# A change to a kernel

A Trainium2 kernel in raw Bass for eight cores. Each change is traced through the code before it is run; then its result is given, and at the end why.

## The inputs

From the reference program:

~~~python
D_MODEL = 2048
BATCH = 1
SEQ = 512
DEPTH = 1
GRID_W = 64
CTX_LEN = 256
EPS = 1e-6
NEG_INF = -1e30
NA_HEADS = 16
NA_HEAD_DIM = 64
NA_WIDTH = NA_HEADS * NA_HEAD_DIM
NA_WIN_H = 8
NA_WIN_W = 16
NA_QBLOCK_W = 16
NA_BAND_W = NA_QBLOCK_W + NA_WIN_W
NA_SCALE = NA_HEAD_DIM ** -0.5
MLA_HEADS = 8
MLA_NOPE_DIM = 128
MLA_ROPE_DIM = 64
MLA_V_DIM = 128
MLA_WIDTH = MLA_HEADS * MLA_V_DIM
MLA_Q_RANK = 768
MLA_KV_RANK = 512
MLA_Q_BLOCK = 128
MLA_SCALE = (MLA_NOPE_DIM + MLA_ROPE_DIM) ** -0.5
ROPE_THETA = 10000.0
PEER_HEADS = 8
PEER_N_KEYS = 128
PEER_N_EXPERTS = PEER_N_KEYS * PEER_N_KEYS
PEER_KEY_DIM = 256
PEER_TOPK = 16
PEER_TOKEN_BLOCK = 128
IN_SPLITS = (NA_WIDTH, NA_WIDTH, NA_WIDTH, MLA_Q_RANK, MLA_KV_RANK, MLA_ROPE_DIM, D_MODEL, D_MODEL)
IN_COLS = sum(IN_SPLITS)
kernel_name = 'hybrid_natten_mla_peer_dit_block'
_drawn_inputs = setup_inputs
def setup_inputs(seed: int = 0) -> dict:
    key = jax.random.key(seed)
    ks = jax.random.split(key, 24)
    f32 = jnp.float32
    L = DEPTH
    def nrm(k, shape, scale):
        return jax.random.normal(k, shape, f32) * scale
    def gain(k, shape):
        return 1.0 + 0.1 * jax.random.normal(k, shape, f32)
    return {
        'x': nrm(ks[0], (BATCH, SEQ, D_MODEL), 1.0),
        'c': nrm(ks[1], (BATCH, D_MODEL), 1.0),
        'ctx': nrm(ks[2], (BATCH, CTX_LEN, D_MODEL), 1.0),
        'c_ctx': nrm(ks[3], (D_MODEL,), 1.0),
        'w_ada': nrm(ks[4], (L, D_MODEL, 6 * D_MODEL), 0.5 * D_MODEL ** -0.5),
        'b_ada': nrm(ks[5], (L, 6 * D_MODEL), 0.01),
        'g_pre_mix': gain(ks[6], (L, D_MODEL)),
        'g_post_mix': gain(ks[7], (L, D_MODEL)),
        'g_pre_ffn': gain(ks[8], (L, D_MODEL)),
        'g_post_ffn': gain(ks[9], (L, D_MODEL)),
        'w_in': nrm(ks[10], (L, D_MODEL, IN_COLS), D_MODEL ** -0.5),
        'na_rpb': nrm(ks[11], (L, NA_HEADS, 2 * NA_WIN_H - 1, 2 * NA_WIN_W - 1), 0.1),
        'mla_g_q': gain(ks[12], (L, MLA_Q_RANK)),
        'mla_w_q_b': nrm(ks[13], (L, MLA_Q_RANK, MLA_HEADS * (MLA_NOPE_DIM + MLA_ROPE_DIM)), MLA_Q_RANK ** -0.5),
        'mla_g_kv': gain(ks[14], (L, MLA_KV_RANK)),
        'mla_w_kv_b': nrm(ks[15], (L, MLA_KV_RANK, MLA_HEADS * (MLA_NOPE_DIM + MLA_V_DIM)), MLA_KV_RANK ** -0.5),
        'w_branch_a': nrm(ks[16], (L, NA_WIDTH, D_MODEL), NA_WIDTH ** -0.5),
        'w_branch_b': nrm(ks[17], (L, MLA_WIDTH, D_MODEL), MLA_WIDTH ** -0.5),
        'w_out': nrm(ks[18], (L, D_MODEL, D_MODEL), D_MODEL ** -0.5),
        'peer_w_query': nrm(ks[19], (L, D_MODEL, PEER_HEADS * PEER_KEY_DIM), D_MODEL ** -0.5),
        'peer_subkeys': nrm(ks[20], (L, PEER_HEADS, 2, PEER_N_KEYS, PEER_KEY_DIM // 2), (PEER_KEY_DIM // 2) ** -0.5),
        'peer_u': nrm(ks[21], (L, PEER_N_EXPERTS, D_MODEL), D_MODEL ** -0.5),
        'peer_v': nrm(ks[22], (L, PEER_N_EXPERTS, D_MODEL), (PEER_HEADS * PEER_TOPK) ** -0.5),
    }
def setup_inputs(seed=0):
    import zlib
    import numpy as np
    out = dict(_drawn_inputs(seed))
    spreads = {}
    factors = {}
    for name, (base, spread) in spreads.items():
        noise = np.random.default_rng([zlib.crc32(name.encode()), seed]).standard_normal(out[name].shape)
        drawn = base * np.exp(spread * noise) if base else spread * noise
        out[name] = jnp.asarray(drawn.astype(out[name].dtype))
    for name, factor in factors.items():
        out[name] = (out[name] * factor).astype(out[name].dtype)
    return out
~~~

## The kernel

This version passes the check below. Parts that the changes do not touch are left out, as marked.

~~~python
import numpy as np
import concourse.bass as bass
from concourse import mybir
F32 = mybir.dt.float32
F32R = mybir.dt.float32r
U32 = mybir.dt.uint32
ALU = mybir.AluOpType
ACT = mybir.ActivationFunctionType
AX = mybir.AxisListType
NCORES = 8
P = 128
D = 2048
KD = D // P
OWN = 64
ROWS, GRID_W = 8, 64
COLS = GRID_W // NCORES
BAND = 24 * ROWS
CTX = 256
NKV = BAND + CTX
T = 512
TC = T + CTX
NCH = TC // P
EPS = 1e-6
MLA_SCALE = float((128 + 64) ** -0.5)
NA_SCALE = 0.125
RANK = 512
NRC = RANK // P
QRANK = 768
PAIRS = 8
MPAIRS = 4
NEXP = 16384
GT2_DVE = 8
GT2_EARLY, GT2_MID = 2, 3
GT2_UNITS = (KD - GT2_DVE) // 2
W_SLOTS = 3
SLOT = 4096
MOD_GROUPS = 4
UNITS = [("ada1", i) for i in range(8)]
for i in range(4):
    UNITS += [("ada1", 8 + 2 * i), ("ada1", 9 + 2 * i), ("ckv", i)]
UNITS += [("ckv", i) for i in range(4, 8)] + [("kpe", 0)]
UNITS += [("ka", 0), ("ka", 1), ("ka", 2), ("ka", 3), ("ka", 4)]
UNITS += [("qa", 0), ("ka", 5), ("qa", 1), ("ka", 6), ("qa", 2), ("ka", 7), ("qa", 3)]
UNITS += [("va", 0), ("cq", 0), ("va", 1), ("cq", 1), ("va", 2), ("cq", 2), ("va", 3), ("cq", 3)]
UNITS += [("va", 4), ("gate", 0), ("gate", 1), ("va", 5), ("qb", 0), ("qb", 1)]
UNITS += [("va", 6), ("qb", 2), ("gate", 2), ("va", 7), ("gate", 3)]
NA_GATES = dict(zip((0, 2, 3, 4, 5, 6, 7, 8), range(4, 12)))
ML_UNITS = [("gate", 12), ("gate", 13), ("gate", 14), ("gate", 15), ("wa", 0), ("wa", 1)]
UNITS += [("gate", i) for i in NA_GATES.values()] + [("wkn", 0)] + ML_UNITS + [("wv", 0)]
UNITS += [("wb", 0), ("wb", 1), ("wa", 2), ("wa", 3), ("wb", 2), ("wb", 3)]
UNITS += [("wo", i) for i in range(8)] + [("wq", i) for i in range(8)] + [("gt2", i) for i in range(GT2_UNITS)]
AT = {u: n for n, u in enumerate(UNITS)}
SIZE = {"ada1": 4096, "ckv": 1024, "kpe": 1024, "ka": 2048, "va": 2048, "qa": 4096, "cq": 3072, "gate": 4096,
        "qb": 3072, "wkn": 4096, "wv": 4096, "wa": 4096, "wb": 4096, "wo": 4096, "wq": 4096, "gt2": 4096}
ADA2 = 48
ADA2_EARLY = 16
ADA2_FROM = 15
A_SLOTS = 2
N_VEC = 58
VEC_B, VEC_PRE, VEC_GQ, VEC_GKV = 0, 32, 48, 54
U_SLOTS = V_SLOTS = 7
GT2_AT = 8
BATCH = 2
BC_SLOTS = 2
K_BANKS = (7, 0)
GATE_BANKS = (7, 4, 7, 4)
ABS_BANKS = (0, 6, 3, 5)
BRANCH_BANKS = ((4, 1), (0, 7))
def build(nc, a):
    m = {}
    def region(at, *spec):
        for name, shape, dt in spec:
            n = (4 * int(np.prod(shape[1:])) + 31) // 32 * 32
            m[name] = nc.alloc_sbuf_tensor_at(name, shape, dt, offset=at)
            at += n
        assert at <= nc.sbuf_usable_end, (spec[0][0], at, nc.sbuf_usable_end)
        return at
    fixed = region(16512,
                   ("ident", [P, P], F32), ("ones", [P, P], F32), ("halves", [P, P], F32),
                   ("iota", [P, 16], F32), ("vecs", [P, N_VEC], F32), ("cvec", [P, 2 * KD], F32), ("csig", [P, 2 * KD], F32),
                   ("csilu", [P, 2 * KD + 32], F32), ("c1", [P, KD], F32), ("mod1", [P, 32, 2], F32), ("scale1", [P, KD, 2], F32),
                   ("eps", [P, 1], F32), ("ckv_ss", [P, 8], F32), ("ckv_root", [P, 8], F32), ("ckv_rs", [P, 8], F32),
                   ("ss", [P, 8], F32), ("root", [P, 8], F32), ("rs", [P, 8], F32),
                   ("nmax", [P, 16], F32), ("nraw", [P, 4], F32), ("rsum", [P, 16], F32), ("rinv", [P, 16], F32),
                   ("own_rope", [P, 2, 32], F32), ("key_rope", [P, 2, NCH, 32], F32),
                   ("h_own", [P, KD, OWN], F32))
    ring = fixed
    a_at = region(ring, ("w", [P, W_SLOTS, SLOT], F32))
    acc_at = region(a_at, ("a_raw", [P, A_SLOTS, D], F32))
    ckv_at = region(acc_at, ("acc", [P, 3, D], F32))
    kv_at = region(ckv_at, ("ckv_tok", [P, NCH, RANK], F32), ("ckvT", [P, NRC, TC], F32), ("kpT", [P, TC], F32))
    x_at = region(kv_at, ("kT", [P, PAIRS, NKV], F32), ("val", [P, 3, 1024], F32), ("val_end", [P, 2, 256], F32))
    rest_at = region(x_at, ("x_kv", [P, KD, NKV], F32))
    region(rest_at, ("x_rest", [P, KD, TC - NKV], F32))
    region(kv_at, ("sq", [P, 2, TC], F32), ("xsum", [P, TC], F32), ("xroot", [P, TC], F32), ("xrs", [P, TC], F32),
           ("mrow", [P, 256], F32))
    region(kv_at + 4 * PAIRS * NKV, ("kpe", [P, NCH, 64], F32), ("kpe_t", [P, NCH, 2, 32], F32))
    region(rest_at, ("qz", [P, PAIRS, 2, OWN], F32), ("qa_sb", [P, 512], F32), ("cqn", [P, 384], F32), ("cqT", [P, 6, OWN], F32),
           ("qn", [P, 512], F32), ("qnT", [P, MPAIRS, P], F32), ("qpe", [P, MPAIRS, 64], F32),
           ("qpe_t", [P, 2, MPAIRS, 32], F32), ("qpT", [P, MPAIRS, P], F32))
    vec_at = region(x_at, ("oaT", [P, PAIRS, OWN], F32), ("obT", [P, 8, OWN], F32), ("sg", [P, 2, 2, 512], F32))
    assert rest_at >= region(vec_at, ("bias", [P, PAIRS, BAND], F32), ("mask", [P, BAND], F32), ("na_p", [P, 2, NKV], F32),
                             ("na_pT", [P, 2, 4, P], F32))
    region(kv_at, ("q_abs", [P, MPAIRS, NRC, P], F32), ("ml_p", [P, 2, TC], F32), ("ml_pT", [P, 2, NCH, P], F32),
           ("olat", [P, 2, NRC, P], F32))
    row_at = region(vec_at, ("g1", [P, 2, 512], F32), ("scale2", [P, 2, 512], F32), ("gate2", [P, 2, 512], F32),
                    ("xo", [P, 2, 512], F32), ("shift2", [P, 2, 512], F32))
    sel_at = region(row_at, ("gt2_rows", [P, 512], F32))
    region(vec_at + 4 * 4096, ("out", [P, 2, 512], F32))
    region(kv_at, ("y", [P, 2, 512], F32), ("yT", [P, KD, OWN], F32), ("zn", [P, 2, 512], F32), ("x1", [P, 2, 512], F32),
           ("h2", [P, 2, 512], F32), ("h2T", [P, KD, OWN], F32))
    pq_at = kv_at + 6 * 4096
    region(ckv_at, ("subk", [P, 16, P], F32), ("q_sb", [P, 2, 512], F32), ("qT", [P, 8, P], F32), ("sc", [P, 8, P], F32),
           ("cand", [P, 2, 256], F32), ("cand2", [P, 4, P], F32), ("cand3", [P, 2, 256], F32))
    region(x_at,
           ("topv", [P, 4, 16], F32), ("topi", [P, 4, 16], U32), ("topf", [P, 4, 16], F32),
           ("tv", [P, 2, 16], F32), ("tpos", [P, 2, 16], U32), ("tab", [P, 2, 2, 16], U32), ("tabf", [P, 2, 2, 16], F32),
           ("eq", [P, 2, 2, 16, 16], F32), ("eqk", [P, 2, 2, 16, 16], F32), ("pick", [P, 2, 2, 16], F32),
           ("te", [P, 4, 16], F32), ("tex", [P, 4, 16], F32), ("tsum", [P, 4], F32), ("tinv", [P, 4], F32))
    region(sel_at, ("sel_i", [P, MPAIRS, 16], F32), ("sel_g", [P, MPAIRS, 16], F32), ("idx", [P, OWN], U32),
           ("gateT", [P, OWN], F32), ("dots", [P, OWN, 2], F32), ("dsum", [P, OWN], F32), ("eact", [P, OWN], F32),
           ("ident_r", [P, P], F32R))
    region(pq_at, ("h2_hi", [P, 2, 512], F32R))
    region(kv_at, ("h2_lo", [P, 2, 512], F32R))
    assert region(x_at, ("wz", [P, OWN, OWN], F32)) <= vec_at + 4096
    n_late = (ckv_at - a_at) // 8192
    slots_at = [a_at + 8192 * i for i in range(n_late)] + [ckv_at + 8192 * i for i in range(3)] + [ring + 8192 * i for i in range(6)]
    assert len(slots_at) >= U_SLOTS + V_SLOTS
    N_EARLY = (n_late + 3) // 2
    for i in range(U_SLOTS):
# ... lines 131 to 134 left out
    M = type("M", (), m)
    ps = nc.alloc_psum_tensor("ps", [P, 8, 512], F32)
# ... lines 137 to 139 left out
    unit_done = sem("unit_done")
# ... lines 141 to 143 left out
    (c_ld, const_ld, x_ld, acc_zero, acc_ld, a_used, g2_ld, g2_used, na_ld, c_stage_ld, subk_ld, out_st) = (sem(n) for n in (
        "c_loaded", "consts_loaded", "x_loaded", "sums_cleared", "sums_seeded", "ada2_added", "gate2_loaded", "gate2_added",
        "na_inputs_loaded", "late_inputs_loaded", "subkeys_loaded", "out_stored"))
# ... lines 147 to 168 left out
    (q_ok, pq_t, qT_ok, sc_mm, sc_ok, tk, te_ok, tex_ok, sel_ok, sel_t, idx_ok, gateT_ok, wz_zero, ident_r_ok, bc, dot_ok,
     dsum_ok, gelu_ok, wz_ok, pv_ok, f_sq, f_n, out_ok) = (sem(n) for n in (
         "query_copied", "query_transposed", "queryT_ready", "key_scores", "key_scores_copied", "topk_step", "top_scores_ready",
         "top_exp_ready", "choice_ready", "choice_transposed", "expert_rows_ready", "expert_gates_ready", "weights_cleared",
         "ident_r_ready", "h2_rows_spread", "dots_ready", "dots_added", "gelu_ready", "weights_ready", "rows_added", "ffn_squares",
         "ffn_normed", "out_ready"))
    def done(unit, i):
        return AT[unit, i] + 1
    half = lambda h: slice(OWN * h, OWN * h + OWN)
    def parts(k):
        return (M.x_kv[:, k, 0:BAND], 0), (M.x_kv[:, k, BAND:NKV], 1), (M.x_rest[:, k, :], 0)
    with nc.Block() as block:
        @block.sync
        def _(sp):
            sp.dma_start(M.cvec[:, :], a["cvec"]).then_inc(c_ld, 16)
            sp.dma_start(M.x_kv[:, :, :], a["xT"][:, :, 0:NKV]).then_inc(x_ld, 16)
            sp.dma_start(M.x_rest[:, :, :], a["xT"][:, :, NKV:TC]).then_inc(x_ld, 16)
            for name in ("ident", "ones", "halves", "iota", "vecs", "own_rope", "key_rope"):
                sp.dma_start(m[name][:], a[name]).then_inc(const_ld, 16)
            for n, (name, i) in enumerate(UNITS):
                if n >= W_SLOTS:
                    sp.wait_ge(unit_done, n - W_SLOTS + 1)
                size = SIZE[name]
                sp.dma_start(M.w[:, n % W_SLOTS, 0:size], a[name][i]).then_inc(w_ld[n % W_SLOTS], 16)
                if (name, i) == ("wa", 1):
                    sp.wait_ge(ml_s, MPAIRS)
                    for t in ("g1", "scale2", "gate2", "xo"):
                        sp.dma_start(m[t][:, :, :], a[t]).then_inc(c_stage_ld, 16)
                    sp.dma_start(M.gt2_rows[:, :], a["b_gt2"]).then_inc(c_stage_ld, 16)
                if (name, i) == ("wb", 1):
                    sp.wait_ge(ml_pv, MPAIRS)
                    sp.dma_start(M.subk[:, :, :], a["subk"]).then_inc(subk_ld, 16)
            sp.wait_ge(out_ok, 1)
            sp.dma_start(a["out"], M.out[:, :, :]).then_inc(out_st, 16)
            sp.wait_ge(out_st, 16)
        @block.gpsimd
        def _(pool):
            pool.memset(M.acc[:, :, :], 0.0).then_inc(acc_zero, 1)
            pool.wait_ge(acc_zero, 1)
            pool.dma_start(M.acc[0:1, :, :].rearrange("p s n -> p (s n)"), a["b_ada2"]).then_inc(acc_ld, 16)
            pool.wait_ge(unit_done, done("ada1", ADA2_FROM))
            for u in range(ADA2):
                if u >= A_SLOTS:
                    pool.wait_ge(a_used, u - A_SLOTS + 1)
                pool.dma_start(M.a_raw[:, u % A_SLOTS, :], a["ada2"][u]).then_inc(a_ld[u % A_SLOTS], 16)
            pool.wait_ge(unit_done, done("kpe", 0))
            pool.memset(M.qz[:, :, :, :], 0.0).then_inc(qz_zero, 1)
            pool.wait_ge(a_used, ADA2)
            for u in range(GT2_DVE):
                if u:
                    pool.wait_ge(g2_used, u)
                pool.dma_start(M.a_raw[:, 0, :], a["gt2_dve"][u]).then_inc(g2_ld, 16)
            def gather(t, slots, ld, src):
                pool.indirect_dma_start(slots[t % len(slots)][:, :], None, a[src],
                                        bass.IndirectOffsetOnAxis(ap=M.idx[:, t:t + 1], axis=0)
                                        ).then_inc(ld[t % len(slots)], 16)
            pool.wait_ge(idx_ok, 1)
            for t in range(OWN + 2):
                if t == N_EARLY:
                    pool.wait_ge(unit_done, done("gt2", GT2_UNITS - 1))
                if t < OWN:
                    if t >= U_SLOTS:
                        pool.wait_ge(dot_ok, 2 * (t - U_SLOTS) + 2)
                    gather(t, u_slot, u_ld, "peer_u")
                if t >= 2:
                    if t - 2 >= V_SLOTS:
                        pool.wait_ge(pv_ok, t - 2 - V_SLOTS + 1)
                    gather(t - 2, v_slot, v_ld, "peer_v")
        @block.scalar
        def _(act):
# ... lines 239 to 241 left out
            for k in range(KD):
                if k >= 2:
                    act.wait_ge(sq_sum, k)
                act.activation(M.sq[:, k % 2, 0:NKV], M.x_kv[:, k, :], ACT.Square)
                act.activation(M.sq[:, k % 2, NKV:TC], M.x_rest[:, k, :], ACT.Square).then_inc(sq_ok, 1)
            act.wait_ge(ss_ok, 1)
            act.wait_ge(eps_ok, 1)
            act.activation(M.xroot[:, :], psf[:, 1024:1024 + TC], ACT.Sqrt, bias=M.eps[:, 0:1], scale=1.0 / D).then_inc(xroot_ok, 1)
            for g in range(MOD_GROUPS):
                act.wait_ge(unit_done, done("ada1", 4 * g + 3))
                if g:
                    act.wait_ge(cols_ok, g)
                act.activation(M.mrow[:, :], ps[:, 7, 0:256], ACT.Copy).then_inc(rows_ok, 1)
                act.wait_ge(scale1_ok, g + 1)
                for k in (4 * g + 1, 4 * g + 3):
# ... lines 257 to 260 left out
                    last.then_inc(h_odd, 1)
            act.wait_ge(unit_done, done("ckv", 7))
            for c in range(NCH):
                act.activation(M.ckv_tok[:, c, :], ps[:, c, :], ACT.Square, accum_out=M.ckv_ss[:, c:c + 1]).then_inc(ckv_sq, 1)
# ... lines 265 to 270 left out
            def k_copy(b):
                act.wait_ge(unit_done, done("ka", b))
                act.activation(M.kT[:, b, :], ps[:, K_BANKS[b % 2], 0:NKV], ACT.Copy).then_inc(k_ok, 1)
            def ckvT_copy(r):
                act.wait_ge(ckv_t, r + 1)
                b = 1 + 2 * (r % 2)
                act.activation(M.ckvT[:, r, :], psf[:, 512 * b:512 * b + TC], ACT.Copy,
                               scale=M.vecs[:, VEC_GKV + r:VEC_GKV + r + 1]).then_inc(ckvT_ok, 1)
# ... lines 279 to 285 left out
            act.wait_ge(kp_t, 1)
            act.activation(M.kpT[0:64, :], psf[0:64, 2560:2560 + TC], ACT.Copy).then_inc(kpT_ok, 1)
            for b in range(3, PAIRS):
                k_copy(b)
            def v_copy(g):
                act.wait_ge(unit_done, done("va", 4 * g + 3))
                act.activation(M.val[:, :, 512 * g:512 * g + 512], ps[:, 1:4, :], ACT.Copy)
                act.activation(M.val_end[:, g, :], ps[:, 4, 0:256], ACT.Copy).then_inc(v_ok, 1)
            act.wait_ge(unit_done, done("qa", 3))
            act.activation(M.qa_sb[:, :], ps[:, 5, :], ACT.Copy).then_inc(qa_ok, 1)
            act.wait_ge(qa_t, 1)
            act.wait_ge(qz_zero, 1)
            for p in range(2):
                z = half(p)
                last = act.activation(M.qz[z, :, p, :].rearrange("p (h c) t -> p h c t", h=2),
                                      ps[z, 0, :].rearrange("p (c h t) -> p h c t", h=2, t=OWN), ACT.Copy, scale=NA_SCALE)
            last.then_inc(qz_ok, 1)
            v_copy(0)
            act.wait_ge(unit_done, done("cq", 3))
            act.activation(M.cqn[:, :], ps[:, 6, 0:384], ACT.Square, accum_out=M.ss[:, 0:1]).then_inc(cq_sq, 1)
            act.wait_ge(ssum_mm, 1)
            act.activation(M.root[:, 0:1], ps[:, 5, 0:1], ACT.Sqrt, bias=M.eps[:, 0:1], scale=1.0 / QRANK).then_inc(root_ok, 1)
            act.wait_ge(rs_ok, 1)
            act.activation(M.cqn[:, :], ps[:, 6, 0:384], ACT.Copy, scale=M.rs[:, 0:1]).then_inc(cqn_ok, 1)
            act.wait_ge(unit_done, done("qb", 2))
            act.activation(M.qn[:, :], ps[:, 5, :], ACT.Copy).then_inc(qb_ok, 1)
            v_copy(1)
            act.dma_start(M.bias[:, :, :], a["bias"]).then_inc(na_ld, 16)
            act.dma_start(M.mask[:, :], a["mask"]).then_inc(na_ld, 16)
            def gate_copy(b):
                act.wait_ge(unit_done, done("gate", 4 * b + 3))
                act.activation(M.sg[:, b // 2, b % 2, :], ps[:, GATE_BANKS[b], :], ACT.Copy).then_inc(gate_ok, 1)
            act.wait_ge(q_t, 1)
            act.activation(M.qnT[:, :, :], ps[:, 1, :].rearrange("p (c n) -> p c n", n=P), ACT.Copy).then_inc(qnT_ok, 1)
            act.wait_ge(qp_t, 1)
            act.activation(M.qpT[0:64, :, :], ps[0:64, 2, :].rearrange("p (c n) -> p c n", n=P), ACT.Copy).then_inc(qpT_ok, 1)
            gate_copy(0)
            def na_exp_(s):
                act.wait_ge(na_max, s + 1)
                act.activation(M.na_p[:, s % 2, :], ps[:, 6 * (s % 2), 0:NKV], ACT.Exp, bias=M.nmax[:, s:s + 1],
                               accum_out=M.rsum[:, s:s + 1]).then_inc(na_exp, 1)
            def na_pT_(s):
                act.wait_ge(na_t, s + 1)
                b = 3 + 2 * (s % 2)
                act.activation(M.na_pT[:, s % 2, 0:3, :], ps[:, b, 0:384].rearrange("p (c n) -> p c n", n=P), ACT.Copy)
                act.activation(M.na_pT[half(s % 4 // 2), s % 2, 3, :], ps[half(s % 4 // 2), b, 384:512], ACT.Copy).then_inc(na_pT, 1)
            for s in range(PAIRS + 2):
                if s < PAIRS:
                    if s >= 2:
                        act.wait_ge(na_t, s - 1)
                    na_exp_(s)
                if 1 <= s <= PAIRS:
                    na_pT_(s - 1)
                if s == 5:
# ... lines 340 to 342 left out
            for c in range(MPAIRS):
                if c == MPAIRS - 1:
                    act.wait_ge(unit_done, done("wkn", 0))
                else:
                    act.wait_ge(abs_mm, c + 1)
                act.activation(M.q_abs[:, c, :, :], ps[:, ABS_BANKS[c], :].rearrange("p (r n) -> p r n", n=P), ACT.Copy
                               ).then_inc(abs_ok, 1)
            for s in range(MPAIRS + 3):
                if s == 4:
                    gate_copy(3)
                if s < MPAIRS:
# ... lines 354 to 356 left out
                    act.activation(M.ml_p[:, s % 2, :], psf[:, 1024 * (s % 2):1024 * (s % 2) + TC], ACT.Exp,
                                   bias=M.nmax[:, 8 + s:9 + s], scale=MLA_SCALE, accum_out=M.rsum[:, 8 + s:9 + s]).then_inc(ml_exp, 1)
                if 1 <= s <= MPAIRS:
                    act.wait_ge(ml_t, s)
# ... lines 361 to 364 left out
            for j in range(2):
# ... lines 366 to 369 left out
                last.then_inc(yT_ok, 1)
            act.wait_ge(unit_done, done("wo", 7))
            act.activation(M.zn[:, :, :], ps[:, 2:4, :], ACT.Square, accum_out=M.ss[:, 1:2]).then_inc(z_sq, 1)
            act.wait_ge(ssum_mm, 2)
            act.activation(M.root[:, 1:2], ps[:, 0, 0:1], ACT.Sqrt, bias=M.eps[:, 0:1], scale=1.0 / D).then_inc(root_ok, 1)
            act.wait_ge(x1_ok, 1)
            act.activation(M.h2[:, :, :], M.x1[:, :, :], ACT.Square, accum_out=M.ss[:, 2:3]).then_inc(x1_sq, 1)
            act.wait_ge(ssum_mm, 3)
            act.activation(M.root[:, 2:3], ps[:, 1, 0:1], ACT.Sqrt, bias=M.eps[:, 0:1], scale=1.0 / D).then_inc(root_ok, 1)
            for j in range(2):
                act.wait_ge(h2_t, j + 1)
# ... lines 381 to 386 left out
            for j in range(2):
                act.wait_ge(unit_done, done("wq", 4 * j + 3))
                act.activation(M.q_sb[:, j, :], ps[:, 6 + j, :], ACT.Copy).then_inc(q_ok, 1)
                act.wait_ge(pq_t, j + 1)
# ... lines 391 to 403 left out
            act.wait_ge(ssum_mm, 4)
            act.activation(M.root[:, 3:4], ps[:, 2, 0:1], ACT.Sqrt, bias=M.eps[:, 0:1], scale=1.0 / D).then_inc(root_ok, 1)
        @block.vector
        def _(dve):
# ... lines 408 to 414 left out
            for k in range(KD):
                dve.wait_ge(sq_ok, k + 1)
                dve.wait_ge(sq_sum, k + 1)
                dve.tensor_tensor(M.xsum[:, :], M.xsum[:, :], M.sq[:, k % 2, :], ALU.add).then_inc(sq_sum, 1)
            dve.wait_ge(xroot_ok, 1)
            dve.reciprocal(M.xrs[:, :], M.xroot[:, :]).then_inc(xrs_ok, 1)
            dve.wait_ge(xrs_ok, 1)
            for k in range(KD):
                dve.tensor_tensor(M.x_kv[:, k, :], M.x_kv[:, k, :], M.xrs[:, 0:NKV], ALU.mult)
                dve.tensor_tensor(M.x_rest[:, k, :], M.x_rest[:, k, :], M.xrs[:, NKV:TC], ALU.mult).then_inc(xn_ok, 1)
            dve.wait_ge(const_ld, 16 * 7)
            dve.wait_ge(xn_ok, KD)
            for g in range(MOD_GROUPS):
                ks = slice(4 * g, 4 * g + 4)
                dve.wait_ge(cols_ok, g + 1)
                for t in range(2):
                    kt = slice(KD * t + 4 * g, KD * t + 4 * g + 4)
                    dve.tensor_tensor(M.mod1[:, kt, :].rearrange("p (j n) c -> p j n c", n=2),
                                      ps[:, 6, 0:256].rearrange("p (n t j r) -> p t j n r", n=2, t=2, j=2)[:, t, :, :, 0:2],
                                      M.vecs[:, VEC_B + KD * t + 4 * g:VEC_B + KD * t + 4 * g + 4].rearrange("p (j n) -> p j n", n=2)
                                      .unsqueeze(3).to_broadcast([P, 2, 2, 2]), ALU.add).then_inc(mod1_ok, 1)
                dve.wait_ge(mod1_ok, 2 * g + 2)
                dve.scalar_tensor_tensor(M.scale1[:, ks, :], M.mod1[:, KD + 4 * g:KD + 4 * g + 4, :], 1.0,
                                         M.vecs[:, VEC_PRE + 4 * g:VEC_PRE + 4 * g + 4].unsqueeze(2).to_broadcast([P, 4, 2]),
                                         ALU.add, ALU.mult).then_inc(scale1_ok, 1)
                dve.wait_ge(scale1_ok, g + 1)
                for k in (4 * g, 4 * g + 2):
                    for x, c in parts(k):
                        last = dve.tensor_scalar(x, x, M.scale1[:, k, c:c + 1],
                                                 M.mod1[:, k, c:c + 1], ALU.mult, ALU.add)
                    last.then_inc(h_even, 1)
            dve.wait_ge(h_even, KD // 2)
            dve.wait_ge(h_odd, KD // 2)
            dve.tensor_copy(M.h_own[:, :, :], M.x_kv[:, :, 0:OWN]).then_inc(h_own_ok, 1)
            def ada2(u):
                k, s = u % KD, u // KD
                dve.wait_ge(a_ld[u % A_SLOTS], 16 * (u // A_SLOTS + 1))
                if u:
                    dve.wait_ge(a_used, u)
                dve.scalar_tensor_tensor(M.acc[:, s, :], M.a_raw[:, u % A_SLOTS, :], M.c1[:, k:k + 1], M.acc[:, s, :],
                                         ALU.mult, ALU.add).then_inc(a_used, 1)
            dve.wait_ge(csilu_ok, 3)
            dve.wait_ge(acc_ld, 16)
            for u in range(ADA2_EARLY):
                ada2(u)
            dve.wait_ge(ckv_root_ok, 1)
            dve.reciprocal(M.ckv_rs[:, 0:NCH], M.ckv_root[:, 0:NCH]).then_inc(ckv_rs_ok, 1)
            def rope(out, src, tmp, cos, sin, mul, mul_n, ok):
                x1, x2 = src[:, :, 0:32], src[:, :, 32:64]
                dve.tensor_tensor(tmp[0], x2, sin, ALU.mult)
                dve.tensor_tensor(tmp[1], x1, sin, ALU.mult)
                dve.tensor_tensor(out[:, :, 0:32], x1, cos, ALU.mult)
                dve.tensor_tensor(out[:, :, 32:64], x2, cos, ALU.mult).then_inc(mul, 1)
                dve.wait_ge(mul, mul_n)
                dve.tensor_tensor(out[:, :, 0:32], out[:, :, 0:32], tmp[0], ALU.subtract)
                dve.tensor_tensor(out[:, :, 32:64], out[:, :, 32:64], tmp[1], ALU.add).then_inc(ok, 1)
            dve.wait_ge(unit_done, done("kpe", 0))
            rope(M.kpe, ps[:, 6, 0:64 * NCH].rearrange("p (c n) -> p c n", n=64), [M.kpe_t[:, :, i, :] for i in range(2)],
                 M.key_rope[:, 0], M.key_rope[:, 1], kpe_mul, 1, kpe_ok)
            for u in range(ADA2_EARLY, ADA2):
                ada2(u)
            dve.wait_ge(a_used, ADA2)
            def gate2_chunk(u):
                dve.wait_ge(g2_ld, 16 * (u + 1))
                raw, total = M.a_raw[:, 0, :], M.a_raw[:, 1, :]
                if u:
                    dve.wait_ge(g2_used, u)
                    dve.scalar_tensor_tensor(total, raw, M.c1[:, u:u + 1], total, ALU.mult, ALU.add).then_inc(g2_used, 1)
                else:
                    dve.tensor_scalar(total, raw, M.c1[:, 0:1], None, ALU.mult).then_inc(g2_used, 1)
            for u in range(GT2_EARLY):
                gate2_chunk(u)
            dve.wait_ge(root_ok, 1)
            dve.reciprocal(M.rs[:, 0:1], M.root[:, 0:1]).then_inc(rs_ok, 1)
            dve.wait_ge(cq_t, 1)
            dve.tensor_tensor(M.cqT[:, :, :].rearrange("p (h c) t -> p h c t", h=2),
                              ps[:, 0, 0:384].rearrange("p (c h t) -> p h c t", h=2, t=OWN),
                              M.vecs[:, VEC_GQ:VEC_GQ + 6].rearrange("p (h c) -> p h c", h=2).unsqueeze(3).to_broadcast([P, 2, 3, OWN]),
                              ALU.mult).then_inc(cqT_ok, 1)
            for u in range(GT2_EARLY, GT2_MID):
                gate2_chunk(u)
            dve.wait_ge(unit_done, done("qb", 2))
            rope(M.qpe, ps[:, 6, 0:256].rearrange("p (c n) -> p c n", n=64), [M.qpe_t[:, i] for i in range(2)],
                 M.own_rope[:, 0, :].unsqueeze(1).to_broadcast([P, MPAIRS, 32]),
                 M.own_rope[:, 1, :].unsqueeze(1).to_broadcast([P, MPAIRS, 32]), qp_mul, 1, qp_ok)
            def softmax_norm(p, exp, n, col, rinv, probs):
                dve.wait_ge(exp, n)
                dve.reciprocal(M.rinv[:, col:col + 1], M.rsum[:, col:col + 1]).then_inc(rinv, 1)
                dve.wait_ge(rinv, n)
                dve.tensor_scalar(p, p, M.rinv[:, col:col + 1], None, ALU.mult).then_inc(probs, 1)
            dve.wait_ge(na_ld, 32)
            dve.tensor_tensor(M.bias[:, :, :], M.bias[:, :, :], M.mask[:, :].unsqueeze(1).to_broadcast([P, PAIRS, BAND]),
                              ALU.add).then_inc(bm_ok, 1)
            dve.wait_ge(bm_ok, 1)
            for s in range(PAIRS + 2):
                if s < PAIRS:
                    b = 6 * (s % 2)
                    dve.wait_ge(na_s, s + 1)
                    dve.tensor_tensor(ps[:, b, 0:BAND], ps[:, b, 0:BAND], M.bias[:, s, :], ALU.add).then_inc(na_add, 1)
                    dve.wait_ge(na_add, s + 1)
                    dve.tensor_reduce(M.nmax[:, s:s + 1], ps[:, b, 0:NKV], AX.X, ALU.max, negate=True).then_inc(na_max, 1)
                    softmax_norm(M.na_p[:, s % 2, :], na_exp, s + 1, s, na_rinv, na_p)
                if s >= 2:
                    dve.wait_ge(na_pv, s - 1)
                    for p in range(2):
                        last = dve.tensor_copy(M.oaT[half(p), s - 2, :], ps[half(p), 1 + s % 2, half(p)])
                    last.then_inc(na_o, 1)
            for s in range(MPAIRS + 3):
                if s < MPAIRS:
                    dve.wait_ge(ml_s, s + 1)
                    dve.tensor_reduce(M.nraw[:, s:s + 1], psf[:, 1024 * (s % 2):1024 * (s % 2) + TC], AX.X, ALU.max, negate=True
                                      ).then_inc(ml_raw, 1)
                    dve.wait_ge(ml_raw, s + 1)
                    dve.tensor_scalar(M.nmax[:, 8 + s:9 + s], M.nraw[:, s:s + 1], MLA_SCALE, None, ALU.mult).then_inc(ml_max, 1)
                    softmax_norm(M.ml_p[:, s % 2, :], ml_exp, s + 1, 8 + s, ml_rinv, ml_p)
                if 2 <= s < MPAIRS + 2:
                    dve.wait_ge(ml_pv, s - 1)
                    dve.tensor_tensor(M.olat[:, s % 2, :, :], ps[:, 7, :].rearrange("p (r n) -> p r n", n=P),
                                      M.vecs[:, VEC_GKV:VEC_GKV + NRC].unsqueeze(2).to_broadcast([P, NRC, P]), ALU.mult
                                      ).then_inc(ml_olat, 1)
                if s >= 3:
# ... lines 536 to 546 left out
            for j in range(2):
                dve.wait_ge(unit_done, done("wb", 2 * j + 1))
                for i in range(2):
                    dve.tensor_tensor(M.sg[:, i, j, :], M.sg[:, i, j, :], ps[:, BRANCH_BANKS[j][i], :], ALU.mult).then_inc(y_part, 1)
                dve.wait_ge(y_part, 2 * j + 2)
                dve.tensor_tensor(M.y[:, j, :], M.sg[:, 0, j, :], M.sg[:, 1, j, :], ALU.add).then_inc(y_ok, 1)
                if j == 0:
                    dve.wait_ge(conv_mm, 3)
# ... lines 555 to 561 left out
            dve.wait_ge(zn_ok, 1)
            dve.tensor_tensor(M.x1[:, :, :], M.xo[:, :, :], M.zn[:, :, :], ALU.add).then_inc(x1_ok, 1)
            dve.wait_ge(root_ok, 3)
            dve.reciprocal(M.rs[:, 2:3], M.root[:, 2:3]).then_inc(rs_ok, 1)
            dve.wait_ge(rs_ok, 3)
            dve.scalar_tensor_tensor(M.h2[:, :, :], M.x1[:, :, :], M.rs[:, 2:3], M.scale2[:, :, :], ALU.mult, ALU.mult).then_inc(h2n_ok, 1)
            dve.wait_ge(h2n_ok, 1)
            dve.tensor_tensor(M.h2[:, :, :], M.h2[:, :, :], M.shift2[:, :, :], ALU.add).then_inc(h2_ok, 1)
            dve.wait_ge(h2_hi_ok, 1)
            dve.tensor_tensor(M.h2_lo[:, :, :], M.h2[:, :, :], M.h2_hi[:, :, :].bitcast(F32), ALU.subtract).then_inc(h2_lo_ok, 1)
            step = [0]
            def did(ins):
                ins.then_inc(tk, 1)
                step[0] += 1
            def after():
                dve.wait_ge(tk, step[0])
# ... lines 578 to 638 left out
            def weigh(b):
                ts = slice(BATCH * b, BATCH * b + BATCH)
                dve.wait_ge(gelu_ok, b + 1)
                diagonal = M.wz[:, :, :].rearrange("p t s -> p (t s)")[:, BATCH * b * (OWN + 1):(BATCH * (b + 1) - 1) * (OWN + 1) + 1:OWN + 1]
                dve.tensor_tensor(diagonal, M.eact[:, ts], M.gateT[:, ts], ALU.mult).then_inc(wz_ok, 1)
            dve.wait_ge(gateT_ok, 1)
            dve.wait_ge(wz_zero, 1)
            for t in range(OWN):
# ... lines 647 to 654 left out
                if t % BATCH == BATCH - 1:
                    dve.wait_ge(dot_ok, 2 * t + 2)
                    ts = slice(t - BATCH + 1, t + 1)
                    dve.tensor_tensor(M.dsum[:, ts], M.dots[:, ts, 0], M.dots[:, ts, 1], ALU.add).then_inc(dsum_ok, 1)
                if t % BATCH == 0 and t:
                    weigh(t // BATCH - 1)
                if t == GT2_AT:
                    dve.wait_ge(unit_done, done("gt2", GT2_UNITS - 1))
                    for q in range(4):
                        r = slice(32 * q, 32 * q + 1)
# ... lines 665 to 676 left out
            dve.wait_ge(f_n, 1)
            dve.tensor_tensor(M.out[:, :, :], M.x1[:, :, :], M.zn[:, :, :], ALU.add).then_inc(out_ok, 1)
        @block.tensor
        def _(pe):
            def w_ready(name, i):
                n = AT[name, i]
                pe.wait_ge(w_ld[n % W_SLOTS], 16 * (n // W_SLOTS + 1))
                return M.w[:, n % W_SLOTS, 0:SIZE[name]]
            def rows(bank, name, i, xT, k0, first, last, width=512):
                w = w_ready(name, i).rearrange("p (k h n) -> p k h n", h=2, n=width)
                n = w.shape[1]
                for k in range(n):
                    for h in range(2):
                        t = pe.matmul(ps[half(h), bank, 0:width], xT[:, k0 + k, :], w[:, k, h, :],
                                      start=first and k == 0, stop=last and k == n - 1)
                t.then_inc(unit_done, 1)
            def ada1_unit(n):
                g, i = n // 4, n % 4
                w = w_ready("ada1", n).rearrange("p (k n) -> p k n", n=1024)
                if i == 0 and g:
                    pe.wait_ge(rows_ok, g)
                for kk in range(4):
                    k = 4 * i + kk
                    for q in range(4):
                        t = pe.matmul(ps[32 * q:32 * q + 32, 7, 0:256], M.csilu[:, 2 * k:2 * k + 32], w[:, kk, 256 * q:256 * q + 256],
                                      start=(k == 0), stop=(k == KD - 1))
                t.then_inc(unit_done, 1)
            def mod_columns(g):
                pe.wait_ge(rows_ok, g + 1)
                if g:
                    pe.wait_ge(mod1_ok, 2 * g)
                for n in range(2):
                    t = pe.transpose(ps[:, 6, P * n:P * n + P], M.mrow[:, P * n:P * n + P], M.ident[:, :])
                t.then_inc(cols_ok, 1)
            def chunk(c, k):
                if P * c + P <= NKV:
                    return [(slice(0, P), M.x_kv[:, k, P * c:P * c + P])]
                if P * c >= NKV:
                    return [(slice(0, P), M.x_rest[:, k, P * c - NKV:P * c + P - NKV])]
                return [(half(0), M.x_kv[:, k, P * c:NKV]), (half(1), M.x_rest[:, k, 0:P * c + P - NKV])]
            def ckv_unit(u):
                w = w_ready("ckv", u).rearrange("p (k n) -> p k n", n=RANK)
                for i in range(2):
                    k = 2 * u + i
                    pe.wait_ge(h_odd if k % 2 else h_even, k // 2 + 1)
                    for c in range(NCH):
                        for rows_of, x in chunk(c, k):
                            t = pe.matmul(ps[rows_of, c, :], x, w[:, i, :], start=(k == 0), stop=(k == KD - 1))
                t.then_inc(unit_done, 1)
            pe.wait_ge(csilu_ok, 2)
            for i in range(4):
# ... lines 728 to 730 left out
            pe.matmul(ps[:, 2, :], M.ones[:, :], M.xsum[:, 0:512], start=True, stop=True)
            pe.matmul(ps[:, 3, 0:TC - 512], M.ones[:, :], M.xsum[:, 512:TC], start=True, stop=True).then_inc(ss_ok, 1)
            mod_columns(0)
            for i in range(4, 8):
# ... lines 735 to 747 left out
            for c in range(NCH):
                for k in range(KD):
                    for rows_of, x in chunk(c, k):
                        t = pe.matmul(ps[rows_of, 6, 64 * c:64 * c + 64], x, w[:, k, :], start=(k == 0), stop=(k == KD - 1))
            t.then_inc(unit_done, 1)
            def k_block(b):
                w = w_ready("ka", b).rearrange("p (k n) -> p k n", n=P)
                if b == 1:
                    pe.wait_ge(ckv_ok, NCH)
                if b >= 2:
                    pe.wait_ge(k_ok, b - 1)
                for k in range(KD):
                    t = pe.matmul(ps[:, K_BANKS[b % 2], 0:NKV], w[:, k, :], M.x_kv[:, k, :],
                                  start=(k == 0), stop=(k == KD - 1))
                t.then_inc(unit_done, 1)
            def ckvT(r):
                if r >= 2:
                    pe.wait_ge(ckvT_ok, r - 1)
                for c in range(NCH):
                    at = 512 * (1 + 2 * (r % 2)) + P * c
                    t = pe.transpose(psf[:, at:at + P], M.ckv_tok[:, c, P * r:P * r + P], M.ident[:, :])
                t.then_inc(ckv_t, 1)
# ... lines 770 to 780 left out
            def own_unit(bank, name, i, width=512):
                rows(bank, name, i, M.h_own, 4 * i, i == 0, i == 3, width)
            def gate_unit(i):
                b = i // 4
                if i % 4 == 0 and b >= 2:
                    pe.wait_ge(gate_ok, b - 1)
                rows(GATE_BANKS[b], "gate", i, M.h_own, 4 * (i % 4), i % 4 == 0, i % 4 == 3)
            def square_sum(col, bank):
                pe.matmul(ps[:, bank, 0:1], M.halves[:, :], M.ss[:, col:col + 1], start=True, stop=True).then_inc(ssum_mm, 1)
            def v_unit(n):
                g, k0 = n // 4, 4 * (n % 4)
                w = w_ready("va", n).rearrange("p (k n) -> p k n", n=512)
                if g and k0 == 0:
                    pe.wait_ge(v_ok, g)
                for k in range(k0, k0 + 4):
                    for c in range(3):
                        pe.matmul(ps[:, 1 + c, :], M.x_kv[:, k, P * c:P * c + P], w[:, k - k0, :], start=(k == 0), stop=(k == KD - 1))
                    for h in range(2):
                        t = pe.matmul(ps[half(h), 4, 0:256], M.x_kv[:, k, 3 * P:NKV], w[:, k - k0, 256 * h:256 * h + 256],
                                      start=(k == 0), stop=(k == KD - 1))
                t.then_inc(unit_done, 1)
            def qb_unit(i):
                w = w_ready("qb", i).rearrange("p (k n) -> p k n", n=1536)
                for kk in range(2):
                    k = 2 * i + kk
                    for h in range(2):
                        pe.matmul(ps[half(h), 5, :], M.cqT[:, k, :], w[:, kk, 512 * h:512 * h + 512], start=(k == 0), stop=(k == 5))
                    for h in range(2):
                        t = pe.matmul(ps[half(h), 6, 0:256], M.cqT[:, k, :], w[:, kk, 1024 + 256 * h:1280 + 256 * h],
                                      start=(k == 0), stop=(k == 5))
                t.then_inc(unit_done, 1)
            k_block(3)
            k_block(4)
# ... lines 814 to 823 left out
            pe.wait_ge(qa_ok, 1)
            pe.wait_ge(k_ok, PAIRS)
            for c in range(4):
                t = pe.transpose(ps[:, 0, P * c:P * c + P], M.qa_sb[:, P * c:P * c + P], M.ident[:, :])
# ... lines 828 to 860 left out
            for s in range(PAIRS + 2):
# ... lines 862 to 868 left out
                if 1 <= s <= PAIRS:
                    q = s - 1
                    pe.wait_ge(na_p, q + 1)
                    if q >= 2:
                        pe.wait_ge(na_pT, q - 1)
                    for c in range(3):
                        pe.transpose(ps[:, 3 + 2 * (q % 2), P * c:P * c + P], M.na_p[:, q % 2, P * c:P * c + P], M.ident[:, :])
                    pe.matmul(ps[half(q % 4 // 2), 3 + 2 * (q % 2), 3 * P:512], M.na_p[:, q % 2, 3 * P:NKV], M.ident[:, :],
                              start=True, stop=True).then_inc(na_t, 1)
                if s >= 2:
                    q = s - 2
                    pe.wait_ge(na_pT, q + 1)
                    if q == 0:
                        pe.wait_ge(qnT_ok, 1)
# ... lines 883 to 892 left out
            for c in range(MPAIRS):
                for h in range(2):
                    for r in range(NRC):
                        t = pe.matmul(ps[:, ABS_BANKS[c], P * r + OWN * h:P * r + OWN * h + OWN], w[:, 2 * c + h, P * r:P * r + P],
                                      M.qnT[:, c, half(h)], start=True, stop=True)
                t.then_inc(unit_done if c == MPAIRS - 1 else abs_mm, 1)
            pe.wait_ge(na_o, PAIRS)
            for s in range(MPAIRS + 3):
                if s < MPAIRS:
# ... lines 902 to 953 left out
            def mod2_rows(section, bank):
                pe.wait_ge(a_used, KD * (section + 1))
                for j in range(2):
                    for h in range(2):
                        at = 1024 * j + 512 * h
                        t = pe.matmul(ps[half(h), bank + j, :], M.ones[:, 0:OWN], M.acc[:, section, at:at + 512],
                                      start=True, stop=True)
                t.then_inc(conv_mm, 1)
            def transposed(x, j, bank, sem_done):
                for c in range(4):
                    t = pe.transpose(ps[:, bank, P * c:P * c + P], x[:, j, P * c:P * c + P], M.ident[:, :])
                t.then_inc(sem_done, 1)
# ... lines 966 to 1015 left out
            def gt2_unit(i):
                w = w_ready("gt2", i).rearrange("p (k n) -> p k n", n=D)
                for kk in range(2):
                    k = GT2_DVE + 2 * i + kk
                    for q in range(4):
                        t = pe.matmul(ps[32 * q:32 * q + 1, 3, :], M.c1[:, k:k + 1], w[:, kk, 512 * q:512 * q + 512],
                                      start=False, stop=(k == KD - 1))
                t.then_inc(unit_done, 1)
            for i in range(GT2_UNITS):
                gt2_unit(i)
# ... lines 1026 to 1031 left out
            def spread(t, j):
                n = 2 * t + j
                if n >= BC_SLOTS:
                    pe.wait_ge(dot_ok, n - BC_SLOTS + 1)
                for h in range(2):
                    out, pick = ps[:, 4 + 2 * (n % BC_SLOTS) + h, :], M.ident_r[:, OWN * h + t:OWN * h + t + 1].to_broadcast([P, P])
                    pe.matmul(out, pick, M.h2_hi[:, j, :], start=True, stop=False)
                    last = pe.matmul(out, pick, M.h2_lo[:, j, :], start=False, stop=True)
                last.then_inc(bc, 1)
            def add_rows(t):
                pe.wait_ge(wz_ok, t // BATCH + 1)
                pe.wait_ge(v_ld[t % V_SLOTS], 16 * (t // V_SLOTS + 1))
                for j in range(2):
                    for h in range(2):
                        at = 1024 * j + 512 * h
                        last = pe.matmul(ps[half(h), j, :], M.wz[:, t, :], v_slot[t % V_SLOTS][:, at:at + 512],
                                         start=(t == 0), stop=(t == OWN - 1))
                last.then_inc(pv_ok, 1)
# ... lines 1050 to 1069 left out
def row_form(x):
    return np.ascontiguousarray(x.reshape(OWN, 2, 2, 512).transpose(2, 0, 1, 3).reshape(P, 2, 512))
def core_tokens(c):
    own = list(range(COLS * c, COLS * c + COLS))
    start = min(max(COLS * c - 8, 0), GRID_W - BAND // ROWS)
    band = [x for x in range(start, start + BAND // ROWS) if x not in own]
    rest = [x for x in range(GRID_W) if x not in own and x not in band]
    return [np.array([(r, x) for r in range(ROWS) for x in cols]) for cols in (own, band, rest)]
def shared_arrays(b_ada, w_ada, g_pre_mix, g_post_mix, g_pre_ffn, g_post_ffn, w_in, mla_g_q, mla_w_q_b, mla_g_kv, mla_w_kv_b,
# ... lines 1079 to 1081 left out
    qa, ka, va, cq, ckv, kpe, ga, gb = (w_in[0][:, e[i]:e[i + 1]] for i in range(8))
    def by_rows(w, width=512):
        k, n = w.shape
        return con(w.reshape(k // 512, 4, P, n // (2 * width), 2, width).transpose(3, 0, 2, 1, 4, 5)).reshape(-1, P, 8 * width)
# ... lines 1086 to 1094 left out
    return {
# ... lines 1096 to 1098 left out
        "iota": np.tile(np.arange(16, dtype=np.float32), (P, 1)),
# ... lines 1100 to 1119 left out
def core_arrays(core, x, ctx, na_rpb):
# ... lines 1121 to 1123 left out
    def rotation(t):
        inv = (10000.0 ** (-np.arange(16, dtype=np.float32) / np.float32(16))).astype(np.float32)
        ang = (t.astype(np.float32)[:, :, None] * inv).reshape(len(t), 32)
        return np.stack([np.cos(ang), np.sin(ang)]).astype(np.float32)
# ... lines 1128 to 1133 left out
    return {
        "xT": np.ascontiguousarray(tokens.T.reshape(KD, P, TC).transpose(1, 0, 2)),
        "xo": row_form(x[0][index(own)]),
        "own_rope": np.ascontiguousarray(np.tile(rotation(own), (1, 2, 1)).transpose(1, 0, 2)),
        "key_rope": np.ascontiguousarray(key_rope.reshape(2, NCH, P, 32).transpose(2, 0, 1, 3)),
        "bias": np.ascontiguousarray(na_rpb[0][:, dy, dx].reshape(PAIRS, 2, OWN, BAND).transpose(1, 2, 0, 3).reshape(P, PAIRS, BAND)),
        "mask": np.tile(np.where((off >= 0) & (off < 16), np.float32(0), np.float32(-1e30)), (2, 1)).astype(np.float32),
    }
def program(nc, arrays):
    a = {k: nc.dram_tensor(k, x.shape, F32, kind="ExternalInput").ap() for k, x in arrays.items()}
    a["out"] = nc.dram_tensor("out", (P, 2, 512), F32, kind="ExternalOutput").ap()
    build(nc, a)
# ... lines 1146 to 1161 left out
~~~

## The check

Each version is built for the chip and then run in the instruction-level simulator with its race detector on. The run must end, and the outputs must be finite and agree with the reference within bounds. A version can fail by a data race, a semaphore race, a deadlock, NaN or inf, wrong values, a read of memory that it has not written, or a refusal by the build. The simulator fills memory that was never written with NaN and refuses most reads of bytes that still belong to an earlier tile.

## Change 1, to the kernel above

~~~diff
--- before.py
+++ after.py
@@ -46,14 +46,15 @@
 UNITS += [("va", 6), ("qb", 2), ("gate", 2), ("va", 7), ("gate", 3)]
 NA_GATES = dict(zip((0, 2, 3, 4, 5, 6, 7, 8), range(4, 12)))
 ML_UNITS = [("gate", 12), ("gate", 13), ("gate", 14), ("gate", 15), ("wa", 0), ("wa", 1)]
-UNITS += [("gate", i) for i in NA_GATES.values()] + [("wkn", 0)] + ML_UNITS + [("wv", 0)]
+UNITS += [("gate", i) for i in NA_GATES.values()] + [("wkn", 0)] + ML_UNITS[:2] + [("wv", 0)] + ML_UNITS[2:]
 UNITS += [("wb", 0), ("wb", 1), ("wa", 2), ("wa", 3), ("wb", 2), ("wb", 3)]
 UNITS += [("wo", i) for i in range(8)] + [("wq", i) for i in range(8)] + [("gt2", i) for i in range(GT2_UNITS)]
 AT = {u: n for n, u in enumerate(UNITS)}
 SIZE = {"ada1": 4096, "ckv": 1024, "kpe": 1024, "ka": 2048, "va": 2048, "qa": 4096, "cq": 3072, "gate": 4096,
         "qb": 3072, "wkn": 4096, "wv": 4096, "wa": 4096, "wb": 4096, "wo": 4096, "wq": 4096, "gt2": 4096}
 ADA2 = 48
-ADA2_EARLY = 16
+ADA2_EARLY = 5
+ADA2_CLEAR = 10
 ADA2_FROM = 15
 A_SLOTS = 2
 N_VEC = 58
@@ -91,7 +92,8 @@
     kv_at = region(ckv_at, ("ckv_tok", [P, NCH, RANK], F32), ("ckvT", [P, NRC, TC], F32), ("kpT", [P, TC], F32))
     x_at = region(kv_at, ("kT", [P, PAIRS, NKV], F32), ("val", [P, 3, 1024], F32), ("val_end", [P, 2, 256], F32))
     rest_at = region(x_at, ("x_kv", [P, KD, NKV], F32))
-    region(rest_at, ("x_rest", [P, KD, TC - NKV], F32))
+    end_at = region(rest_at, ("x_rest", [P, KD, TC - NKV], F32))
+    region(end_at, ("bias", [P, PAIRS, BAND], F32), ("mask", [P, BAND], F32))
     region(kv_at, ("sq", [P, 2, TC], F32), ("xsum", [P, TC], F32), ("xroot", [P, TC], F32), ("xrs", [P, TC], F32),
            ("mrow", [P, 256], F32))
     region(kv_at + 4 * PAIRS * NKV, ("kpe", [P, NCH, 64], F32), ("kpe_t", [P, NCH, 2, 32], F32))
@@ -99,8 +101,7 @@
            ("qn", [P, 512], F32), ("qnT", [P, MPAIRS, P], F32), ("qpe", [P, MPAIRS, 64], F32),
            ("qpe_t", [P, 2, MPAIRS, 32], F32), ("qpT", [P, MPAIRS, P], F32))
     vec_at = region(x_at, ("oaT", [P, PAIRS, OWN], F32), ("obT", [P, 8, OWN], F32), ("sg", [P, 2, 2, 512], F32))
-    assert rest_at >= region(vec_at, ("bias", [P, PAIRS, BAND], F32), ("mask", [P, BAND], F32), ("na_p", [P, 2, NKV], F32),
-                             ("na_pT", [P, 2, 4, P], F32))
+    assert rest_at >= region(vec_at, ("na_p", [P, 2, NKV], F32), ("na_pT", [P, 2, 4, P], F32))
     region(kv_at, ("q_abs", [P, MPAIRS, NRC, P], F32), ("ml_p", [P, 2, TC], F32), ("ml_pT", [P, 2, NCH, P], F32),
            ("olat", [P, 2, NRC, P], F32))
     row_at = region(vec_at, ("g1", [P, 2, 512], F32), ("scale2", [P, 2, 512], F32), ("gate2", [P, 2, 512], F32),
@@ -185,6 +186,8 @@
             sp.dma_start(M.x_rest[:, :, :], a["xT"][:, :, NKV:TC]).then_inc(x_ld, 16)
             for name in ("ident", "ones", "halves", "iota", "vecs", "own_rope", "key_rope"):
                 sp.dma_start(m[name][:], a[name]).then_inc(const_ld, 16)
+            for name in ("bias", "mask"):
+                sp.dma_start(m[name][:], a[name]).then_inc(na_ld, 16)
             for n, (name, i) in enumerate(UNITS):
                 if n >= W_SLOTS:
                     sp.wait_ge(unit_done, n - W_SLOTS + 1)
@@ -211,8 +214,9 @@
                 if u >= A_SLOTS:
                     pool.wait_ge(a_used, u - A_SLOTS + 1)
                 pool.dma_start(M.a_raw[:, u % A_SLOTS, :], a["ada2"][u]).then_inc(a_ld[u % A_SLOTS], 16)
-            pool.wait_ge(unit_done, done("kpe", 0))
-            pool.memset(M.qz[:, :, :, :], 0.0).then_inc(qz_zero, 1)
+                if u == ADA2_CLEAR:
+                    pool.wait_ge(unit_done, done("kpe", 0))
+                    pool.memset(M.qz[:, :, :, :], 0.0).then_inc(qz_zero, 1)
             pool.wait_ge(a_used, ADA2)
             for u in range(GT2_DVE):
                 if u:
@@ -310,8 +314,6 @@
             act.wait_ge(unit_done, done("qb", 2))
             act.activation(M.qn[:, :], ps[:, 5, :], ACT.Copy).then_inc(qb_ok, 1)
             v_copy(1)
-            act.dma_start(M.bias[:, :, :], a["bias"]).then_inc(na_ld, 16)
-            act.dma_start(M.mask[:, :], a["mask"]).then_inc(na_ld, 16)
             def gate_copy(b):
                 act.wait_ge(unit_done, done("gate", 4 * b + 3))
                 act.activation(M.sg[:, b // 2, b % 2, :], ps[:, GATE_BANKS[b], :], ACT.Copy).then_inc(gate_ok, 1)
@@ -457,6 +459,9 @@
             dve.wait_ge(acc_ld, 16)
             for u in range(ADA2_EARLY):
                 ada2(u)
+            dve.wait_ge(na_ld, 32)
+            dve.tensor_tensor(M.bias[:, :, :], M.bias[:, :, :], M.mask[:, :].unsqueeze(1).to_broadcast([P, PAIRS, BAND]),
+                              ALU.add).then_inc(bm_ok, 1)
             dve.wait_ge(ckv_root_ok, 1)
             dve.reciprocal(M.ckv_rs[:, 0:NCH], M.ckv_root[:, 0:NCH]).then_inc(ckv_rs_ok, 1)
             def rope(out, src, tmp, cos, sin, mul, mul_n, ok):
@@ -502,9 +507,6 @@
                 dve.reciprocal(M.rinv[:, col:col + 1], M.rsum[:, col:col + 1]).then_inc(rinv, 1)
                 dve.wait_ge(rinv, n)
                 dve.tensor_scalar(p, p, M.rinv[:, col:col + 1], None, ALU.mult).then_inc(probs, 1)
-            dve.wait_ge(na_ld, 32)
-            dve.tensor_tensor(M.bias[:, :, :], M.bias[:, :, :], M.mask[:, :].unsqueeze(1).to_broadcast([P, PAIRS, BAND]),
-                              ALU.add).then_inc(bm_ok, 1)
             dve.wait_ge(bm_ok, 1)
             for s in range(PAIRS + 2):
                 if s < PAIRS:
~~~

### Trace

1. The diff, in order.
- UNITS: `("wv", 0)` moves from after ML_UNITS to between `("gate", 13)` and `("gate", 14)`. This touches AT, ring slots `n % 3`, `w_ld`, and every `done(...)` after gate 13.
- ADA2_EARLY goes from 16 to 5, and ADA2_CLEAR = 10 is new.
- `bias` and `mask` move from `vec_at` to after `x_rest`. `na_p` and `na_pT` move down to `vec_at`.
- SP loads bias and mask (`na_ld` 2×16) before the unit loop. The two ACT loads go.
- Pool's wait on kpe and its memset of `qz` move inside the ada2 loop, after u = 10.
- DVE's bias+mask add moves after the first five ada2 steps. `dve.wait_ge(bm_ok, 1)` stays.

2. Does the new region fit? In bytes per partition:
- The fixed block is 9152, so fixed ends at 16512 + 9152 = 25664.
- w takes 49152 → 74816, a_raw 16384 → 91200, acc 24576 → 115776.
- ckv_tok, ckvT and kpT take 27648 → 143424.
- kT, val and val_end take 28672 → 172096.
- x_kv takes 28672 → 200768, and x_rest 16·320·4 = 20480 → 221248.
- bias takes 6144 → 227392, and mask 768 → 228160.

The Trainium skill's SBUF page gives 224 KiB = 229376 active per partition, and the code starts at 16512, above a 16 KiB scratch. That leaves about 1,200 bytes spare. It fits if the scratch lies below the start, as that offset suggests.

3. Does anything else write 221248..228160? The `qz` family takes 17408 bytes from 200768 and ends at 218176. The row buffers from vec_at = 184384 take 20480 and then 2048, ending at 206912. The selection buffers add about 1.9 KiB. None of these reaches bias.

4. Is `na_p` at 184384 safe over `x_kv`? `na_exp_` follows `v_copy(1)` on ACT, which waits for va 7, the last unit to read `x_kv`. The qa, gate and cq units read `h_own` instead. The removed ACT DMAs took no wait with them, so this closes on `act.wait_ge(unit_done, done("va", 4 * g + 3))`.

5. Bias itself: the DMAs fill it, `dve.wait_ge(na_ld, 32)` needs both, and the add is in place. `bm_ok` is waited before the first reader. Both tensor inputs start at partition 0, so they share a quadrant. Closed.

6. Can the Pool change deadlock? DVE runs u = 0..4, giving a_used = 5. Pool issues u = 6 at a_used ≥ 5 and blocks at u = 7, which needs 6. DVE then waits for `ckv_root_ok` and for kpe, neither of which needs Pool. After the rope, DVE resumes. Pool at u = 10 needs a_used ≥ 9 and gets it, then clears `qz`. The kpe unit is past, so the PE has no `x_rest` read left. The last trip, u = 47, needs a_used ≥ 46. Closed.

7. Now the ring. Call AT of wkn W.
- Before: gate12 W+1, gate13 W+2, gate14 W+3, gate15 W+4, wa0 W+5, wa1 W+6, wv W+7.
- After: gate12 W+1, gate13 W+2, wv W+3, gate14 W+4, gate15 W+5, wa0 W+6, wa1 W+7.

The counts are equal, so wb 0 stays at W+8. SP loads unit n once `unit_done` ≥ n - 2. `unit_done` carries no name: it rises in the order in which the PE finishes units.

8. Does the PE now finish wv third? No tensor-engine line is in the diff. The MLA loop on the PE, lines 902 to 953, is left out, but the neighbours bound it. DVE makes olat at s = 2..5 after `ml_pv`, and wv can only multiply olat. The fourth `ml_pv` needs the ACT copy of the fourth transposed `ml_p`, which is at ACT's s = 4, after `gate_copy(3)`. Before the change `gate_copy(3)` waited for gate 15 at W+5. So in the unchanged PE order gates 12..15 finish before wv is used up.

9. Slots under the new table: gate 13 done makes unit_done W+3, and SP loads gate 15 (n = W+5) into gate 13's old slot, which is free. Gate 14, finished next by the PE, makes it W+4. SP's `sp.wait_ge(unit_done, n - W_SLOTS + 1)` for wa0 (n = W+6) passes, and the DMA writes slot (W+6) % 3 = (W+3) % 3. That is wv's slot, and wv is still to be multiplied with later olat pairs. The count was earned by gate 14, not by wv.

10. Does a wait of the PE's order that write against its wv read? `w_ready("wv", 0)` asks for `w_ld` ≥ 16·((W+3)//3 + 1), which wv's own load satisfied. wa0's load raises the same semaphore by another 16, which the wv read does not ask for. So the wa0 write and the matmul reads of wv have no ordering line between them, and the weights may be wa0's.

11. Is there a second consequence? `gate_copy(3)` now waits for done(gate 15) = W+6. In the PE's order the four gates bring only W+5, so the sixth must be wa0 or wv. wa0 writes bank 4 (`BRANCH_BANKS[0][0]`), which still holds the fourth gate until that copy. wv's last use needs ACT past that copy. If the hidden PE lines wait for `gate_ok` before wa0, as bank 4 requires, both sides stand still for ever.

12. Which comes first? SP issues wa0 as soon as gate 14 ends. DVE's `if s >= 3` block after olat suggests that the first wv product falls around the PE's s = 3, with olat of pair 0. That is before ACT's s = 4 wait can halt anything. The overwrite should therefore meet a wv read before the standstill. The exact placement lies in left-out lines, so a hang is the runner-up. The moves of bias, mask and the clear are expected to hold. The forecast is failure, first as a DMA write of wa0 racing the PE's reads of wv in the shared ring slot.

Verdict before the run: it fails with a data race (chance of passing: 7 in 100).

### Result

The version failed with a data race.

~~~text
RaceCondition: Single-core race (core 0)
READ(w_74) without proper synchronization with prior op WRITE(w_74) that updates w_loaded1 to 384, but this READ only waited on w_loaded1 >= 368. The prior op is SDMA packets on HWDGE queue of SP (qSPDynamicHW) engines 0,1,2,3,4,5,6,7,8,9,10,11,12,13,14,15 (#82 on engine 0).
Prior Instruction I-324 :  SP DMACopy wait:S[unit_done]>=68 out=[dt.float32@w_74_set+4096:[[12288, 128], [1, 4096]]] in=[dt.float32@wa_set:[[4096, 128], [1, 4096]]] queue=qSPDynamicHW mode=Copy oob_is_err=True cce_op=AluOpType.bypass single_packet=False ant_dge_precooked=True  update:S[w_loaded1]+=16
Current Instruction I-3899 :  PE Matmult wait:S[ml_probsT]>=3 out=[dt.float32@ps_set+3328:[[4096, 128], [1, 64]]] in=[dt.float32@olat_111_set:[[1024, 128], [1, 64]], dt.float32@w_74_set+4096:[[12288, 128], [1, 128]]] start_tensor_calc=True stop_tensor_calc=False tile_size=(128, 128) tile_position=(0, 0) 
~~~

## Why change 1 failed

Another version passed the same check. Against the failing version:

~~~diff
--- before.py
+++ after.py
@@ -46,7 +46,7 @@
 UNITS += [("va", 6), ("qb", 2), ("gate", 2), ("va", 7), ("gate", 3)]
 NA_GATES = dict(zip((0, 2, 3, 4, 5, 6, 7, 8), range(4, 12)))
 ML_UNITS = [("gate", 12), ("gate", 13), ("gate", 14), ("gate", 15), ("wa", 0), ("wa", 1)]
-UNITS += [("gate", i) for i in NA_GATES.values()] + [("wkn", 0)] + ML_UNITS[:2] + [("wv", 0)] + ML_UNITS[2:]
+UNITS += [("gate", i) for i in NA_GATES.values()] + [("wkn", 0)] + ML_UNITS + [("wv", 0)]
 UNITS += [("wb", 0), ("wb", 1), ("wa", 2), ("wa", 3), ("wb", 2), ("wb", 3)]
 UNITS += [("wo", i) for i in range(8)] + [("wq", i) for i in range(8)] + [("gt2", i) for i in range(GT2_UNITS)]
 AT = {u: n for n, u in enumerate(UNITS)}
~~~

Change 1 moves `("wv", 0)` ahead of gate 14 in UNITS, but the tensor-engine code is unchanged and still finishes gate 14 before wv. With wkn at 64, the table now reads gate 13 at 66, wv 67, gate 14 68, gate 15 69, wa 0 70.

`unit_done` counts finished units without naming them. Wkn and gates 12, 13 and 14 bring it to 68. SP's wait for wa 0 is `unit_done` ≥ 70 − 3 + 1 = 68, so it passes although unit 67 is not finished. 70 % 3 and 67 % 3 are both 1, so I-324 loads wa 0 over wv's weights and raises `w_loaded1` to 16·24 = 384. Matmult I-3899 reads that slot with olat, covered only by the wv wait 16·23 = 368.

The deciding rule is the code's: the `n - W_SLOTS + 1` wait frees a slot only if the PE finishes units in UNITS order.

The repair's single UNITS line restores that order: wv is 71 in slot 2, and its next user, wa 2 at 74, needs `unit_done` ≥ 72, which includes wv. That is a cure. A chip would be harmed: nothing holds the DMA back from weights still to be multiplied, so wv's product could use wa 0's data.

The trace in hindsight. The forecast was right. Step 9 decided it, finding that gate 14 rather than wv earns the count that releases wa 0 into wv's slot. Step 10 adds the missing order, and the message confirms 68, 368 and 384.

Step 1 overstates one effect: "every `done(...)` after gate 13". Only wv, gates 14 and 15, wa 0 and wa 1 change their numbers; from wb 0 on, at W+8 = 72, every count and slot is as before, as step 7 says.

Step 3 is false in one figure: "The selection buffers add about 1.9 KiB". They are 256·6 + 512·2 = 2560 bytes, ending at 209472, still below bias at 221248.

Steps 8, 11 and 12 rest on left-out PE lines. The message settles that gate 14 came before this wv read and that the race is met first. Step 11's standstill was not run to its end; the passing version lacks its cause, since done(gate 15) is again W+5 = 69, met by the four gates. That version keeps the bias, mask and clear moves and passes in the simulator.

To carry over. When a unit moves in a load table whose slots are freed by an unnamed completion count, check that the consuming engine finishes the units in the same order, and recompute which unit earns the count that frees each slot.
